# A change to a kernel

A Trainium2 kernel in raw Bass. Each change is traced through the code before it is run; then its result is given, and at the end why.

## The inputs

From the reference program:

~~~python
D_MODEL = 1024
BATCH = 1
SEQ = 256
DEPTH = 2
HEAD_DIM = 64
RET_HEADS = 4
RET_DK = 64
RET_DV = 128
DIL_HEADS = 4
SB_HEADS = 4
MIX_WIDTH = RET_HEADS * RET_DV + DIL_HEADS * HEAD_DIM + SB_HEADS * HEAD_DIM
IN_SIZES = (RET_HEADS * RET_DK, RET_HEADS * RET_DK, RET_HEADS * RET_DV, RET_HEADS * RET_DV,
            DIL_HEADS * HEAD_DIM, DIL_HEADS * HEAD_DIM, DIL_HEADS * HEAD_DIM,
            SB_HEADS * HEAD_DIM, SB_HEADS * HEAD_DIM, SB_HEADS * HEAD_DIM)
IN_WIDTH = sum(IN_SIZES)
D_FF = 2816
BLOCK = 128
RET_CHUNK = 128
WINDOWS = (128, 512, 2048)
DILATIONS = (1, 4, 16)
ROPE_THETA = 10000.0
ALPHA = (2.0 * DEPTH) ** 0.25
BETA = (8.0 * DEPTH) ** -0.25
LN_EPS = 1e-5
GN_EPS = 1e-6
FFN_RES = 0.5
N_MOD = 9
GRID_W = 64
CTX_LEN = 256
N_Q_HEADS = 8
N_KV_HEADS = 2
ATTN_WIDTH = N_Q_HEADS * HEAD_DIM
KV_WIDTH = N_KV_HEADS * HEAD_DIM
Q_BLOCK = 128
POOL_WINDOWS = (2, 4, 8, 16)
N_POOL_GROUPS = 4
POOL_GROUP_DIM = 128
CONV_WIDTH = D_MODEL
CONV_K = 3
def setup_inputs(seed=0):
    out = dict(first_inputs(seed))
    for name, value in second_inputs(seed + 1).items():
        if name != "x":
            out[name + "_2"] = value
    return out
def setup_inputs(seed=0):
    import zlib
    import numpy as np
    out = dict(_drawn_inputs(seed))
    spreads = {}
    factors = {'b_ada': 5.326,
     'ctx_2': 8.0,
     'c_ctx_2': 5.193,
     'b_mod_2': 8.0,
     'q_norm_g_2': 8.0,
     'k_norm_g_2': 8.0,
     'pool_scale_2': 8.0}
    for name, (base, spread) in spreads.items():
        noise = np.random.default_rng([zlib.crc32(name.encode()), seed]).standard_normal(out[name].shape)
        drawn = base * np.exp(spread * noise) if base else spread * noise
        out[name] = __import__('jax').numpy.asarray(drawn.astype(out[name].dtype))
    for name, factor in factors.items():
        out[name] = (out[name] * factor).astype(out[name].dtype)
    return out
~~~

## The kernel

This version passes the check below. Parts that the changes do not touch are left out, as marked.

~~~python
from contextlib import ExitStack
import numpy as np
import concourse.bass as bass
from concourse import mybir
F32 = mybir.dt.float32
R32 = mybir.dt.float32r
ALU = mybir.AluOpType
ACT = mybir.ActivationFunctionType
AX_X = mybir.AxisListType.X
P = 128
S = 256
TT = S // P
D = 1024
KC = D // P
FF = 2816
TILES = FF // P
STEP = 2 * P
PAIRS = (TILES - 2) // 4
# ... lines 19 to 31 left out
RET, DIL, STB = 0, 1, 2
QCOL, KCOL, VCOL, VW = (RQ, DQ, SQ), (RK, DK, SK), (RV, DV, SV), (RDV, HD, HD)
MOD2 = 9 * LAYERS
CTX_ROW = MOD2 + 6 * LAYERS
JOBS = CTX_ROW + 2
FIRST_JOBS = 2
JOBS_LAYER = 3 * PAIRS
assert FIRST_JOBS + LAYERS * JOBS_LAYER == JOBS
# ... lines 40 to 45 stand in the diff
class Steps:
    def __init__(self, sem, names):
        self.s, self.names, self.next = sem, list(names), 0
    def at(self, name, inst=0):
        return inst * len(self.names) + self.names.index(name) + 1
# ... lines 51 to 54 left out
def stack_constants():
# ... lines 56 to 59 left out
    out["ones"] = np.ones((P, P), np.float32)
# ... lines 61 to 87 left out
    row, col = np.repeat(np.arange(S // 64), 64).astype(f32), np.tile(np.arange(64), S // 64).astype(f32)
    ang = np.concatenate([(row[:, None] * f), (col[:, None] * f)], 1).astype(f32).astype(np.float64)
# ... lines 90 to 92 left out
    for g, w in enumerate((2, 4, 8, 16)):
# ... lines 94 to 99 left out
CONSTS = ("ident", "ones", "later", "strict", "decay", "windows", "closed", "rope1")
CONSTS2 = ("pool", "w_grp", "rope2", "qk_gain", "p_scale", "w_router", "conv_w", "slot_no")
def build(nc, A, out):
    with ExitStack() as ctx:
        def sb(name, shape):
            return ctx.enter_context(nc.sbuf_tensor(name, shape, F32))
        def sem(name):
            return ctx.enter_context(nc.semaphore(name))
# ... lines 108 to 111 left out
        mod_rows = nc.dram_tensor("mod_rows", [JOBS, D], F32, kind="Internal").ap()
# ... lines 113 to 125 left out
        gain_row = sb("gain_row", [P, D])
        att_0 = sb("att_0", [P, D])
        mod_acc = sb("mod_acc", [P, D])
        mod_bias = sb("mod_bias", [P, 256])
        mod_out = sb("mod_out", [P, 256])
# ... lines 131 to 136 stand in the diff
        scale_c = sb("scale_c", [P, KC])
        u_scale = sb("u_scale", [P, KC])
        u_shift = sb("u_shift", [P, KC])
        gain_c = sb("gain_c", [P, KC])
        bias_c = sb("bias_c", [P, KC])
# ... lines 142 to 148 left out
        K = {n: sb("k_" + n, list(A[n].shape)) for n in CONSTS}
        qm = sb("qm", [P, 12, S])
        psum = ctx.enter_context(nc.psum_tensor("psum", [P, 8, 512], F32))
# ... lines 152 to 161 left out
        silu_g = part(att_0, 0, 2, S)
        h_now = part(att_0, 512, 2, S)
# ... lines 164 to 173 left out
        att = [part(att_0, 0, 2, 3 * P), y_tok[:, :, 0:3 * P]]
# ... lines 175 to 185 left out
        pooledT = part(att_0, 0, 4, S)
# ... lines 187 to 197 left out
        w_router = part(mod_acc, 0, LAYERS, KC * EXPERTS)
        conv_w = part(mod_acc, 256, KC, 3)
        top8 = mod_acc[:, 300:308]
# ... lines 201 to 216 left out
        pe_cols = sem("first_columns_in_psum")
        s_const2 = sem("constants2_loaded")
        s_x = sem("x_loaded")
        landed = [sem(f"landed{s}") for s in range(SLOTS)]
        first_landed = [sem(f"first_mod_landed{c}") for c in range(8)]
# ... lines 222 to 227 stand in the diff
        cond_made = sem("conditions")
        cond_set = sem("cond_now_set")
        mod_taken = sem("mod_taken")
        mod_stored = sem("mod_stored")
        hi_gu = sem("gate_up_high")
# ... lines 233 to 260 left out
        m_pe = steps("mixer_pe", [f"proj{n}" for n in range(12)] + [f"qk{g}" for g in range(6)] + ["A0", "A1"]
                     + sum([([f"B{b}"] if b < 4 else []) + [f"C{b}"] + ([f"A{b + 2}"] if b < 4 else [])
# ... lines 263 to 288 left out
        STEPS = 2 * PAIRS + 1
        LAYER_FILLS = [STEPS + 1] * 3 + [STEPS] * 3 + [3] + [2] * 5
        fills = [LAYERS * n for n in LAYER_FILLS]
        before = {}
# ... lines 293 to 301 left out
        block = ctx.enter_context(nc.Block())
        @block.sync
        def _(sp):
            def mod_bias_row(job, first=False):
                if not first:
# ... lines 307 to 318 stand in the diff
                    b = 4 * job + c
                    if b == 7:
                        mod_bias_row(1)
                        sp.wait_ge(mod_freed[0], 1)
                    sp.dma_start(part(first_mod[b], 0, 2, D), chunk_of(job, c)).then_inc(first_landed[b], 16)
                    if b == 0:
                        sp.wait_ge(zeroed, 1)
                        mod_bias_row(0, True)
            sp.dma_start(x_tok[:, :, :], A["x"].rearrange("(t p) d -> p t d", p=P)).then_inc(s_x, 16)
            def step_weights(l, k, parity, j, used, between=lambda: None):
                names = ("ffn1_w_gate", "ffn1_w_up", "ffn1_w_down") if k == 0 else ("ffn2_w_gate", "ffn2_w_up", "ffn2_w_down")
                b = 3 * ((parity + k) % 2)
                sp.wait_ge(lo_gu, used)
                for n in range(2):
                    src = A[names[n]][ds(l, 1), :, ds(j * STEP, STEP)]
                    sp.dma_start(part(W[:, b + n, :], 0, KC, STEP), src.rearrange("a (k p) n -> p (a k) n", p=P)
                                 ).then_inc(landed[b + n], 16)
                between()
                sp.wait_ge(lo_d, used)
                src = A[names[2]][ds(l, 1), ds(j * STEP, STEP), :]
                sp.dma_start(part(W[:, b + 2, :], 0, 2, D), src.rearrange("a (k p) n -> p (a k) n", p=P)
                             ).then_inc(landed[b + 2], 16)
            def ffn_stream(l, k):
                base = 1 + l * (2 * TILES) + k * TILES
                step_weights(l, k, 0, 0, max(base - 2, 1))
                if l == 0 and k == 0:
                    sp.wait_ge(mod_freed[1], 4)
                if k == 1:
                    sp.wait_ge(m_pe.s, m_pe.at("out", l))
                with sp.Fori(0, PAIRS) as i:
                    for r in range(2):
                        def chunk(c):
                            mod_chunk(l * JOBS_LAYER + i + (FIRST_JOBS + 2 * PAIRS * k), c)
                        step_weights(l, k, r + 1, i * 2 + (r + 1), base + i * 4 + 2 * r, lambda: chunk(2 * r))
# ... lines 353 to 363 stand in the diff
                        sp.wait_ge(pe_down, l * (2 * TILES) + (1 + TILES))
                    elif s >= 6:
                        last = u - 6 if u < MIX_IN_USES else s
                        sp.wait_ge(m_pe.s, m_pe.at(f"proj{2 * (last // 2) + 1}", l))
                    if u < MIX_IN_USES:
                        g, half = u // 2, u % 2
                        src = A["w_in"][ds(l, 1), 512 * half:512 * half + 512, 512 * g:512 * g + 512]
                        dst = part(W[:, s, :], 0, 4, 512)
                    else:
                        r0 = 256 * (u - MIX_IN_USES)
                        src = A["w_out"][ds(l, 1), r0:r0 + 256, :]
                        dst = part(W[:, s, :], 0, 2, D)
                    sp.dma_start(dst, src.rearrange("a (k p) n -> p (a k) n", p=P)).then_inc(landed[s], 16)
                ffn_stream(l, 1)
            sp.wait_ge(m_pe.s, m_pe.at("out", LAYERS - 1))
            for g in (2, 0, 1, 3, 4):
                s = MIXIN_S[g]
                if g == 1:
                    sp.wait_ge(lo_gu, 1 + FFN_TILES)
                    sp.wait_ge(lo_d, 1 + FFN_TILES)
                sp.dma_start(part(W[:, s, :], 0, KC, 256),
                             A["w_mix_in"][:, 256 * g:256 * g + 256].rearrange("(k p) n -> p k n", p=P)
                             ).then_inc(landed[s], 16)
            def rows_of(w, s, g):
                sp.dma_start(part(W[:, s, :], 0, 2, D), w[256 * g:256 * g + 256, :].rearrange("(k p) n -> p k n", p=P)
                             ).then_inc(landed[s], 16)
            for g in range(4):
                if g == 3:
                    sp.wait_ge(pe_down, 1 + FFN_TILES)
                rows_of(A["w_mix_out"], MIXOUT_S[g], g)
            def expert_slot(layer, e, s):
                if s < KC:
                    for n, w in enumerate((A["w_exp_gate"], A["w_exp_up"])):
                        sp.dma_start(W[:, s, D * n:D * n + D], w[layer, ds(e, 1), P * s:P * s + P, :]
                                     .rearrange("a p n -> p (a n)")).then_inc(landed[s], 16)
                else:
                    r0 = 256 * (s - KC)
                    sp.dma_start(part(W[:, s, :], 0, 2, D), A["w_exp_down"][layer, ds(e, 1), r0:r0 + 256, :]
# ... lines 402 to 404 left out
            def expert_stream(layer, first_wait):
                for s in first_wait:
                    sem_, n = first_wait[s]
                    sp.wait_ge(sem_, n)
                    expert_slot(layer, 0, s)
                with sp.Fori(1, EXPERTS) as e:
                    for s in range(SLOTS):
                        sp.wait_ge(e_pe.s, e_pe.at(slot_use(s), e + (EXPERTS * layer - 1)))
# ... lines 413 to 416 left out
            expert_stream(0, dict(sorted(free.items(), key=lambda f: f[1][1] if f[1][0] is m2_pe.s else -1)))
            for u in range(12):
                sp.wait_ge(e_pe.s, e_pe.at(slot_use(u), EXPERTS - 1))
                c0 = D * (u % 3) + 256 * (u // 3)
                sp.dma_start(part(W[:, u, :], 0, KC, 256), A["w_conv_in"][:, c0:c0 + 256]
                             .rearrange("(k p) n -> p k n", p=P)).then_inc(landed[u], 16)
            for s in range(4):
                sp.wait_ge(cv_pe.s, cv_pe.at(f"f{2 * (s // 3) + 1}"))
                rows_of(A["w_conv_out"], s, s)
# ... lines 426 to 428 left out
            for t in range(TT):
                sp.wait_ge(pn_x, 2 + 2 * 9 + t + 1)
                sp.dma_start(out[P * t:P * t + P, :], x_tok[:, t, :]).then_inc(s_out, 16)
            sp.wait_ge(s_out, 16 * TT)
        @block.gpsimd
        def _(pool):
            pool.memset(mod_bias[:, :], 0.0).then_inc(zeroed, 1)
            pool.dma_start(cvec[:, 0, :, :], A["cvec"]).then_inc(s_cvec, 16)
            def columns(s, row, need=None):
                if s:
                    pool.wait_ge(cols_ready, s)
                if need is not None:
                    pool.wait_ge(mod_stored, need)
                    pool.wait_ge(zeroed, 3)
                for n, dst in enumerate((shift_c, scale_c)):
                    pool.dma_start(dst[:, :], mod_rows[ds(row + n, 1), :].rearrange("a (k p) -> p (a k)", p=P)
                                   ).then_inc(cols_landed, 16)
                if s:
                    for n, dst in (("ln_g", gain_c), ("ln_b", bias_c)):
                        pool.dma_start(dst[:, :], A[n][s - 1:s, :].rearrange("a (k p) -> p (a k)", p=P)).then_inc(cols_landed, 16)
            def gate(s, row, need=None):
                if need is not None:
# ... lines 451 to 453 left out
                pool.dma_start(gate_row[:, :], mod_rows[ds(row, 1), :].to_broadcast([P, D])).then_inc(rows_landed, 16)
            def gain(s):
                if s > 1:
                    pool.wait_ge(x_biased, s - 1)
                pool.dma_start(gain_row[:, :], A["ln_g"][ds(s - 1, 1), :].to_broadcast([P, D])).then_inc(gain_landed, 16)
            def bias(s):
                pool.wait_ge(x_gained, s)
                pool.dma_start(gain_row[:, :], A["ln_b"][ds(s - 1, 1), :].to_broadcast([P, D])).then_inc(lnb_landed, 16)
            def set_cond(job, first=False):
                if not first:
                    pool.wait_ge(mod_freed[1], job * 2)
                pool.tensor_copy(cond_now[:, :, :], cond[:, ds(job, 1), :].rearrange("p a k -> p (a k)").unsqueeze(2)
                                 .to_broadcast([P, KC, 32])).then_inc(cond_set, 1)
            pool.wait_ge(cond_made, 1)
            set_cond(0, True)
            for name in CONSTS:
                pool.dma_start(K[name][:], A[name]).then_inc(s_const, 16)
            set_cond(1)
# ... lines 472 to 491 stand in the diff
            for n in range(2):
                pool.dma_start(ctx_mod[:, n, :], mod_rows[CTX_ROW + n:CTX_ROW + n + 1, :].rearrange("a (k p) -> p (a k)", p=P)
                               ).then_inc(ctx_cols, 16)
            gain(6)
            for n in CONSTS2:
                dst = {"pool": pool_c, "w_grp": w_grp, "rope2": rope2, "qk_gain": qk_gain, "p_scale": p_scale,
                       "w_router": w_router, "conv_w": conv_w, "slot_no": slot_no}[n]
                pool.dma_start(dst, A[n]).then_inc(s_const2, 16)
            pool.wait_ge(tr_pe, 4 * 9)
            pool.memset(qm[:, 4:8, :], 0.0).then_inc(qm_clean, 1)
            for s in range(6, 10):
                row = MOD2 + 3 * (s - 6)
                if s > 6:
                    gain(s)
                gate(s, row + 2)
                if s < 9:
                    columns(s + 1, row + 3)
                bias(s)
            gain(10)
            pool.dma_start(bias_late, A["ln_b"][9:10, :].to_broadcast([P, D])).then_inc(lnb_late, 16)
        @block.tensor
        def _(pe):
            ident = K["ident"]
            def mod_quarter(job, done, c, bank=6, first=None):
                if c == 0:
                    if first is None:
                        pe.wait_ge(mod_taken, job)
                    pe.wait_ge(cond_set, done + 1)
                if first is None:
                    pe.wait_ge(mod_landed[c % 2], job * 32 + 16 * (c // 2 + 1 - 2 * FIRST_JOBS))
                else:
                    pe.wait_ge(first_landed[4 * job + c], 16)
                w = W_mod[:, c % 2, :] if first is None else first_mod[4 * job + c]
                for kk in range(2):
                    for q in range(4):
                        ins = pe.matmul(psum[32 * q:32 * q + 32, bank, 0:256], cond_now[:, 2 * c + kk, :],
# ... lines 528 to 538 stand in the diff
                for b in range(4):
                    for q in range(2):
                        for t in range(TT):
                            if b == 0 and q == 0:
                                pe.wait_ge(*ready(t))
# ... lines 544 to 546 left out
            def turn_tile(ready, t):
                pe.wait_ge(pn_x, ready)
# ... lines 549 to 553 left out
            def turn_tiles(first):
                for t in range(TT):
                    turn_tile(first + t, t)
            def turned(inst):
                if inst in UT_TURNS:
                    pe.wait_ge(tr_first, 1 + UT_TURNS.index(inst))
                pe.wait_ge(tr_act, inst + 2)
                pe.wait_ge(tr_dve, inst + 2)
            def ffn(l, k):
                f0 = 1 + l * (2 * TILES) + k * TILES
                def gate_up(t, i=0):
# ... lines 565 to 567 left out
                    for g in range(2):
                        for n, (w, u) in enumerate(((gu_hi, u_hi), (gu_lo, u_hi), (gu_hi, u_lo))):
# ... lines 570 to 576 left out
                def down(t, i=0):
                    pe.wait_ge(lo_d, f0 + i * 4 + (t + 1))
                    pe.wait_ge(dve_h, f0 + i * 4 + (t + 1))
                    for tt in range(TT):
                        for n, (h_, w) in enumerate(((h_hi, d_hi), (h_hi, d_lo), (h_lo, d_hi))):
# ... lines 582 to 591 left out
                with pe.Fori(0, PAIRS) as i:
                    for t in range(1, 5):
                        gate_up(t + 1, i)
                        if t == 3:
                            mod_sum(l * JOBS_LAYER + i + (FIRST_JOBS + 2 * PAIRS * k))
                        down(t, i)
                down(TILES - 1)
                pe.wait_ge(mod_taken, l * JOBS_LAYER + (FIRST_JOBS + PAIRS + 2 * PAIRS * k))
# ... lines 600 to 613 left out
            def mixer(l):
# ... lines 615 to 619 left out
                for g in range(6):
                    for t in range(TT):
                        n = 2 * g + t
                        if n >= 4:
                            pe.wait_ge(m_act.s, m_act.at(f"ev{n - 4}", l))
                        for kc in range(KC):
                            u = 2 * g + kc // 4
# ... lines 627 to 637 stand in the diff
                        pe.wait_ge(m_act.s, m_act.at(f"ev{8 + g}", l))
                    if g == 0:
                        pe.wait_ge(m_dve.s, m_dve.at("rot0", l))
                    if g == 2:
                        pe.wait_ge(m_dve.s, m_dve.at("rot1", l))
# ... lines 643 to 647 left out
                    for n, col in enumerate((QCOL[kind], KCOL[kind])):
                        for t in range(TT):
                            ins = pe.transpose(psum[:, 4 + g % 4, S * n + P * t:S * n + P * t + P],
                                               proj[:, t, col + P * hb:col + P * hb + P], ident[:, :])
                    ins.then_inc(m_pe.sig(f"qk{g}"), 1)
                def scores(b):
                    kind, hb = ATT[b]
                    for hh in range(2):
                        q, k_ = qm[:, NH * kind + 2 * hb + hh, :], kT[:, 2 * kind + hb, :]
                        bk = psum[:, 4 + 2 * (b % 2) + hh, :]
                        if kind == DIL:
# ... lines 659 to 663 left out
                    ins.then_inc(m_pe.sig(f"A{b}"), 1)
                def second(b):
                    kind, hb = ATT[b]
                    bk = psum[:, 4 + 2 * (b % 2):6 + 2 * (b % 2), :]
                    if kind == DIL:
# ... lines 669 to 672 left out
                    else:
                        pe.wait_ge(m_dve.s, m_dve.at(f"lk{b}", l))
                        for hh in range(2):
                            lk = stb_z[:, hh, :]
                            pe.matmul(bk[:, hh, 0:3 * P], K["later"][:, :], lk, start=True, stop=False, skip_group_check=True)
                            ins = pe.matmul(bk[:, hh, P:S], K["ones"][:, :], lk[:, S:3 * P], start=False, stop=True,
                                            skip_group_check=True)
                    ins.then_inc(m_pe.sig(f"B{b}"), 1)
                def values(b):
                    kind, hb = ATT[b]
                    if kind == DIL:
                        pe.wait_ge(m_act.s, m_act.at(f"PT{b}", l))
                    elif kind == STB:
# ... lines 686 to 688 left out
                    for hh in range(2):
                        h, w = 2 * hb + hh, VW[kind]
                        pT = dil_pT[:, hh, :] if kind == DIL else att[b % 2][:, hh, :]
                        v = proj[:, :, VCOL[kind] + w * h:VCOL[kind] + w * h + w]
                        if kind == RET:
                            o = [psum[:, t, w * h:w * h + w] for t in range(TT)]
                        else:
                            o = [psum[:, 1 + kind, S * t + w * h:S * t + w * h + w] for t in range(TT)]
# ... lines 697 to 699 left out
                    ins.then_inc(m_pe.sig(f"C{b}"), 1)
                for g in (2, 4):
                    pe.wait_ge(m_act.s, m_act.at(f"qk{g}", l))
                pe.wait_ge(m_dve.s, m_dve.at("qk5", l))
                scores(0)
# ... lines 705 to 712 stand in the diff
                    if b == 2:
                        pe.wait_ge(m_dve.s, m_dve.at("y0", l))
                    if b == 3:
                        pe.wait_ge(m_dve.s, m_dve.at("y1", l))
                    values(b)
# ... lines 718 to 724 left out
            for job in range(FIRST_JOBS):
                for c in range(4):
                    mod_quarter(job, job, c, bank=job, first=job)
            pe.wait_ge(s_const, 16 * len(CONSTS))
            for job in range(FIRST_JOBS):
                pe.wait_ge(mod_taken, job + 1)
# ... lines 731 to 784 left out
            for n, src in enumerate((ctx_kv[:, 0, 0:P], ctx_kv[:, 1, 0:P], proj2[:, 0, 512:640], proj2[:, 1, 512:640])):
# ... lines 786 to 807 left out
            for n in range(16):
# ... lines 809 to 813 left out
                for c, v in enumerate((ctx_kv[:, 0, kv:kv + HD], ctx_kv[:, 1, kv:kv + HD],
# ... lines 815 to 830 left out
            def experts(layer):
# ... lines 832 to 853 left out
                def expert(e, first):
# ... lines 855 to 867 left out
                    if first:
# ... lines 869 to 892 left out
                    if first:
                        pe.wait_ge(r_act.s, r_act.at("s6", layer))
                        pe.wait_ge(r_dve.s, r_dve.at("s7", layer))
                    for tt in range(TT):
                        for h in range(2):
                            ins = pe.matmul(psum[:, 2 * tt + h, :], GT[:, P * tt:P * tt + P], R[:, 512 * h:512 * h + 512],
                                            start=first, stop=True, skip_group_check=True)
# ... lines 900 to 926 left out
        def _(act):
            copy = ACT.Identity
            def mod_row(job, row=mod_out):
                act.wait_ge(mod_taken, job + 1)
                act.dma_start(mod_rows[ds(job, 1), :].rearrange("a (h n) -> (a h) n", h=4), row[0:97:32, :]
                              ).then_inc(mod_stored, 16)
# ... lines 933 to 938 left out
            def turn_tiles(inst, s, split=False):
                act.wait_ge(tr_pe, inst * 4 + 3)
                for kc in range(KC // 2):
                    src = psum[:, 6, P * kc:P * kc + P]
                    ins = act.activation(uT[:, kc, P:S], src, copy, bias=u_shift[:, kc:kc + 1], scale=u_scale[:, kc:kc + 1])
# ... lines 944 to 947 left out
            def turn_first(inst, s):
                act.wait_ge(cols_ready, s + 1)
                for kc in range(KC):
# ... lines 951 to 953 left out
                    ins = act.activation(uT[:, kc, 0:P], src, copy, bias=u_shift[:, kc:kc + 1], scale=u_scale[:, kc:kc + 1])
# ... lines 955 to 963 left out
            def weights(l, k, t, i=0):
                q = (t // 2 + k) % 2
                fill0 = l * LAYER_FILLS[3 * q] + (0, (PAIRS + 2, PAIRS)[q])[k]
# ... lines 967 to 978 left out
            def ffn(l, k, then=None):
# ... lines 980 to 994 left out
                with act.Fori(0, PAIRS) as i:
                    for t in range(1, 5):
# ... lines 997 to 999 left out
                        if t == 4:
                            mod_row(l * JOBS_LAYER + i + (FIRST_JOBS + 2 * PAIRS * k))
                high_down(TILES - 1)
                if then is not None:
                    high_gate_up(*then, 0)
                silu(TILES - 1)
                if then is not None:
                    high_gate_up(*then, 1)
            def mixer(l):
                for n in range(12):
# ... lines 1010 to 1019 stand in the diff
                    act.wait_ge(m_pe.s, m_pe.at(f"qk{g}", l))
                    for hh in range(2):
# ... lines 1022 to 1027 stand in the diff
                        for t in range(TT):
                            blk = att[b % 2][:, hh, 0:P] if t == 0 else att[b % 2][:, hh, P:3 * P]
                            ins = act.activation(blk, blk, ACT.Exp, bias=neg_max[:, b // 2, 2 * hh + t:2 * hh + t + 1])
                    ins.then_inc(m_act.sig(f"exp{b}"), 1)
                def logs(b):
                    act.wait_ge(m_dve.s, m_dve.at(f"na{b}", l))
                    act.activation(stb_l, stb_l, ACT.Exp)
                    act.drain()
                    act.activation(stb_l, stb_l, ACT.Ln, bias=K["ones"][:, 0:1]).then_inc(m_act.sig(f"ln{b}"), 1)
# ... lines 1037 to 1040 left out
                def stick(b):
                    act.wait_ge(m_dve.s, m_dve.at(f"s{b}", l))
                    act.activation(att[b % 2], att[b % 2], ACT.Exp).then_inc(m_act.sig(f"a{b}"), 1)
                exps(0)
                logs(1)
# ... lines 1046 to 1056 stand in the diff
            act.wait_ge(s_cvec, 16)
            act.activation(cvec[:, 1, :, :], cvec[:, 0, :, :], ACT.Sigmoid).then_inc(cond_sig, 1)
            for job in range(FIRST_JOBS):
                mod_row(job, first_row[job])
            act.wait_ge(s_const, 16 * len(CONSTS))
# ... lines 1062 to 1078 left out
            act.activation(ctx_mod[:, 1, :], ctx_mod[:, 1, :], copy, bias=K["ones"][:, 0:1])
            act.drain()
            for b in range(4):
# ... lines 1082 to 1084 left out
                for q in range(2):
                    kc = 2 * b + q
                    ins = act.activation(ctx_uT[:, kc, :], psum[:, 4 + b, S * q:S * q + S], copy, bias=ctx_mod[:, 0, kc:kc + 1],
# ... lines 1088 to 1117 left out
            def exp2(n):
                act.wait_ge(m2_dve.s, m2_dve.at(f"max{n}"))
                act.activation(prob[:, n % 2, :], psum[:, 4 + n % 2, :], ACT.Exp, bias=key_max[:, n:n + 1], scale=HD ** -0.5,
# ... lines 1121 to 1129 left out
            def experts(layer):
                act.wait_ge(r_dve.s, r_dve.at("max", layer))
                for t in range(TT):
                    ins = act.activation(routeT[:, t, EXPERTS:2 * EXPERTS], psum[:, 4, EXPERTS * t:EXPERTS * t + EXPERTS], ACT.Exp,
                                         bias=neg_max[:, 0, t:t + 1], accum_out=den[:, t:t + 1])
                ins.then_inc(r_act.sig("exp"), 1)
                for kc in (0, 2, 4, 6):
                    act.wait_ge(r_pe.s, r_pe.at(f"g{kc}", layer))
                    act.activation(xeT[:, kc, 0:P], psum[:, kc, 0:P], copy, bias=u_shift[:, kc:kc + 1], scale=u_scale[:, kc:kc + 1]
                                   ).then_inc(r_act.sig(f"g{kc}"), 1)
                def expert(e, first):
# ... lines 1141 to 1143 left out
                    if first:
                        for kc in (0, 2, 4, 6):
                            act.wait_ge(r_pe.s, r_pe.at(f"s{kc}", layer))
                            act.activation(xeT[:, kc, P:4 * P], psum[:, kc % 4, 0:3 * P], copy, bias=u_shift[:, kc:kc + 1],
# ... lines 1148 to 1166 left out
                act.activation(conv_b[:, fb % 2, :], bk[:, 0:S], copy).then_inc(cv_act.sig(f"f{fb}"), 1)
            norm_turn(9, 12)
            experts(1)
            for t in range(TT):
                root(9, t)
# ... lines 1172 to 1178 stand in the diff
                        dve.drain()
                    if kk == 0 or b == b0:
                        dve.wait_ge(mod_landed[c % 2], job * 32 + 16 * (c // 2 + 1 - 2 * FIRST_JOBS))
                    w = part(W_mod[:, c % 2, :], 0, 2, D)[:, kk, :]
# ... lines 1183 to 1200 stand in the diff
                    dve.wait_ge(*evacuated)
                if s:
                    dve.scalar_tensor_tensor(u_scale[:, :], scale_c[:, :], 1.0, gain_c[:, :], add, mul)
                    dve.scalar_tensor_tensor(u_shift[:, :], scale_c[:, :], 1.0, bias_c[:, :], add, mul)
                    dve.drain()
                    dve.tensor_tensor(u_shift[:, :], u_shift[:, :], shift_c[:, :], add).then_inc(cols_ready, 1)
                else:
                    dve.tensor_copy(u_shift[:, :], psum[:, 2, 0:KC])
                    dve.tensor_scalar(u_scale[:, :], psum[:, 2, KC:2 * KC], 1.0, None, add).then_inc(cols_ready, 1)
# ... lines 1210 to 1216 left out
            def turn_tiles(inst, split=False):
                dve.wait_ge(tr_pe, inst * 4 + 4)
                for kc in range(KC // 2, KC):
                    src = psum[:, 7, P * (kc % 4):P * (kc % 4) + P]
                    ins = dve.tensor_scalar(uT[:, kc, P:S], src, u_scale[:, kc:kc + 1], u_shift[:, kc:kc + 1], mul, add)
                if split:
                    dve.wait_ge(tr_first, 1 + UT_TURNS.index(inst))
# ... lines 1224 to 1239 left out
            def plus_bias(s):
                dve.wait_ge(lnb_landed, s * 16)
                for t in range(TT):
                    ins = dve.tensor_tensor(x_tok[:, t, :], x_tok[:, t, :], gain_row[:, :], add)
                ins.then_inc(x_biased, 1)
            def norm(s, summed, alpha, res, eps, last=False):
                dve.wait_ge(rows_landed, s * 16 + 16)
                if res is not None:
                    dve.tensor_scalar(gate_row[:, :], gate_row[:, :], 1.0, res, add, mul)
# ... lines 1249 to 1255 left out
                def moments(t):
                    dve.drain()
                    dve.scalar_tensor_tensor(tmp[:, t, :], x_tok[:, t, :], alpha, tmp[:, t, :], mul, add)
# ... lines 1259 to 1264 left out
                    dve.tensor_scalar(inv[:, t:t + 1], mv[:, t, 1:2], eps, None, add).then_inc(pn_var, 1)
                def scaled(t):
                    dve.wait_ge(pn_sqrt, 2 * s + t + 1)
                    dve.reciprocal(inv[:, t:t + 1], rstd[:, t:t + 1])
                    if last:
                        dve.scalar_tensor_tensor(tmp[:, t, :], tmp[:, t, :], mv[:, t, 0:1], gain_row[:, :], sub, mul)
                        dve.drain()
                        dve.scalar_tensor_tensor(x_tok[:, t, :], tmp[:, t, :], inv[:, t:t + 1], bias_late[:, :], mul, add
# ... lines 1273 to 1292 left out
            def ffn(l, k, then=None):
# ... lines 1294 to 1313 left out
                    times_gain(s)
                hidden(0)
                with dve.Fori(0, PAIRS) as i:
                    for t in range(1, 5):
                        low_gate_up(l, k, t + 1, i)
# ... lines 1319 to 1329 stand in the diff
                if then is not None:
                    low_gate_up(*then, 0)
                hidden(TILES - 1)
                if then is not None:
                    low_gate_up(*then, 1)
            def rotate(l, kind, table):
                for t in range(TT):
                    if t:
                        dve.drain()
                    x = proj[:, t, QCOL[kind]:QCOL[kind] + 512]
                    x4, a4, b4 = (part(v, 0, 2 * NH, 2, 32) for v in (x, rope_a, rope_b))
                    c_, s_ = (K["rope1"][:, 2 * table + n, t, :] for n in range(2))
                    dve.tensor_tensor(a4, x4, c_.unsqueeze(1).unsqueeze(1).to_broadcast([P, 2 * NH, 2, 32]), mul)
                    s8 = s_.unsqueeze(1).to_broadcast([P, 2 * NH, 32])
                    for n in range(2):
                        dve.tensor_tensor(b4[:, :, n, :], x4[:, :, 1 - n, :], s8, mul)
                    dve.drain()
                    dve.tensor_tensor(x4[:, :, 0, :], a4[:, :, 0, :], b4[:, :, 0, :], sub)
# ... lines 1348 to 1362 stand in the diff
                    dve.wait_ge(m_pe.s, m_pe.at(f"qk{g}", l))
                    for hh in range(2):
# ... lines 1365 to 1370 stand in the diff
                    return x.unsqueeze(1).to_broadcast([P, 2, n])
                def maxima(b):
                    dve.wait_ge(m_pe.s, m_pe.at(f"A{b}", l))
                    a, closed = att[b % 2], K["closed"]
                    dve.scalar_tensor_tensor(a[:, :, 0:P], pair(b)[:, :, 0:P], HD ** -0.5, both(closed[:, P:S], P), mul, add)
                    dve.scalar_tensor_tensor(a[:, :, P:3 * P], pair(b)[:, :, P:3 * P], HD ** -0.5, both(closed[:, :], S), mul, add)
# ... lines 1377 to 1380 left out
                def weighted(b):
                    dve.wait_ge(m_act.s, m_act.at(f"exp{b}", l))
                    for hh in range(2):
                        a, d = att[b % 2][:, hh, :], den[:, 4 * (b // 2) + 2 * hh:4 * (b // 2) + 2 * hh + 2]
                        dve.scalar_tensor_tensor(a[:, 0:P], a[:, 0:P], 1.0, K["windows"][:, P:S], mul, mul, accum_out=d[:, 0:1])
                        ins = dve.scalar_tensor_tensor(a[:, P:3 * P], a[:, P:3 * P], 1.0, K["windows"][:, :], mul, mul,
# ... lines 1387 to 1399 left out
                def neg_abs(b):
                    dve.wait_ge(m_pe.s, m_pe.at(f"A{b}", l))
# ... lines 1402 to 1404 left out
                def mask_own(x):
                    dve.tensor_tensor(x[:, :, 0:P], x[:, :, 0:P], both(K["strict"][:, :], P), mul)
                    return dve.tensor_tensor(x[:, :, S:3 * P], x[:, :, S:3 * P], both(K["strict"][:, :], P), mul)
# ... lines 1408 to 1414 left out
                def sticks(b):
                    dve.wait_ge(m_pe.s, m_pe.at(f"B{b}", l))
                    dve.tensor_tensor(att[b % 2], att[b % 2], pair(b), add).then_inc(m_dve.sig(f"s{b}"), 1)
# ... lines 1418 to 1425 left out
                def decayed(b):
                    dve.wait_ge(m_pe.s, m_pe.at(f"A{b}", l))
                    h = 2 * ATT[b][1]
                    dve.tensor_tensor(att[b % 2][:, :, 0:S], pair(b)[:, :, 0:S], K["decay"][:, h:h + 2, :], mul)
                    dve.tensor_tensor(att[b % 2][:, :, S:3 * P], pair(b)[:, :, S:3 * P], K["decay"][:, h:h + 2, 0:P], mul
                                      ).then_inc(m_dve.sig(f"r{b}"), 1)
                maxima(0)
                neg_abs(1)
                weighted(0)
                keeps(1)
# ... lines 1436 to 1442 stand in the diff
                stick_out(1)
# ... lines 1444 to 1450 stand in the diff
                stick_out(3)
                dve.wait_ge(m_pe.s, m_pe.at("C5", l))
                for t in range(TT):
                    for h in range(NH):
                        dve.bn_stats(stats[:, NH * t + h, :], psum[:, t, RDV * h:RDV * h + RDV])
# ... lines 1456 to 1459 left out
                dve.tensor_scalar(rstd[:, :], mv[:, :, 1], GN_EPS, None, add).then_inc(m_dve.sig("gn_var"), 1)
# ... lines 1461 to 1472 left out
            for sem_ in (hi_gu, hi_d, lo_gu, lo_d, pe_gu, pe_down, act_silu, dve_h, tr_act, tr_dve, pe_mod):
# ... lines 1474 to 1477 left out
            for n, (a, b) in enumerate(((0, MOD2), (MOD2, CTX_ROW), (CTX_ROW, JOBS))):
# ... lines 1479 to 1481 left out
            for job in range(FIRST_JOBS):
                mod_row(job, (mod_freed[1], 2 * job + 2), job, first_row[job])
# ... lines 1484 to 1486 left out
            dve.wait_ge(mod_stored, 16 * FIRST_JOBS)
# ... lines 1488 to 1521 left out
            for t in range(TT):
                dve.tensor_reduce(ms[:, t, :], part(squares[:, t, :], 0, 12, HD), AX_X, add)
            dve.drain()
            dve.tensor_scalar(ms, ms, 1.0 / HD, NORM_EPS, mul, add).then_inc(m2_dve.sig("sq"), 1)
# ... lines 1526 to 1537 left out
            for t in range(TT):
# ... lines 1539 to 1548 left out
                ins = dve.tensor_tensor(x[:, :, :, 1], a[:, :, :, 1], b[:, :, :, 1], add)
# ... lines 1550 to 1574 left out
            def experts(layer):
# ... lines 1576 to 1598 left out
                dve.tensor_tensor_scan(route[X, 3, :], route[X, 1, :], route[X, 1, :], 0.0, add, ALU.max)
# ... lines 1600 to 1608 left out
                for kc in (1, 3, 5, 7):
                    dve.wait_ge(r_pe.s, r_pe.at(f"g{kc}", layer))
                    dve.tensor_scalar(xeT[:, kc, 0:P], psum[:, kc, 0:P], u_scale[:, kc:kc + 1], u_shift[:, kc:kc + 1], mul, add
# ... lines 1612 to 1614 left out
                def expert(e, first):
# ... lines 1616 to 1625 left out
                    if first:
                        for kc in (1, 3, 5, 7):
                            dve.wait_ge(r_pe.s, r_pe.at(f"s{kc}", layer))
                            dve.tensor_scalar(xeT[:, kc, P:4 * P], psum[:, kc % 4, 0:3 * P], u_scale[:, kc:kc + 1],
                                              u_shift[:, kc:kc + 1], mul, add).then_inc(r_dve.sig(f"s{kc}"), 1)
# ... lines 1631 to 1649 left out
            for fb in range(KC):
# ... lines 1651 to 1655 left out
                for j in (1, 2):
                    dve.drain()
                    dve.scalar_tensor_tensor(conv_z[:, q, :], conv_s[:, q, j:j + S], conv_w[:, fb, j:j + 1], conv_z[:, q, :], mul, add)
# ... lines 1659 to 1666 left out
def kernel(**inputs):
# ... lines 1668 to 1684 left out
    mod_b = g["b_mod_2"].reshape(12, D)
    a["mod_b"] = np.concatenate([g["b_ada"].reshape(MOD2, D), mod_b, mod_b[0:2]])
# ... lines 1687 to 1697 left out
    aps = {k[3:]: nc.dram_tensor(k, v.shape, mybir.dt.from_np(v.dtype), kind="ExternalInput").ap() for k, v in a.items()}
    out = nc.dram_tensor("out", (S, D), F32, kind="ExternalOutput").ap()
# ... lines 1700 to 1702 left out
~~~

## The check

Each version is built for the chip and then run in the instruction-level simulator with its race detector on. The run must end, and the outputs must be finite and agree with the reference within bounds. A version can fail by a data race, a semaphore race, a deadlock, NaN or inf, wrong values, a read of memory that it has not written, or a refusal by the build. The simulator fills memory that was never written with NaN and refuses most reads of bytes that still belong to an earlier tile.

## Change 1, to the kernel above

~~~diff
--- before.py
+++ after.py
@@ -40,6 +40,8 @@
 MIX_IN_USES = IN_W * D // (P * 2048)
 MIX_USES = MIX_IN_USES + D * D // (P * 2048)
 MIX_S = tuple(6 + u % 6 for u in range(MIX_IN_USES)) + (0, 1, 2, 6)
+MIX_SUMS = (2, 4, 6, 8, 11)
+MIX_CHUNKS = {2: (0, 2), 6: (2, 10), 8: (10, 14), 10: (14, 18), 12: (18, 20)}
 SLOTS = 12
 UT_TURNS = [0, 1, 3, 4, 5, 7, 9, 10, 11, 12]
 ATT = [(DIL, 0), (STB, 0), (DIL, 1), (STB, 1), (RET, 0), (RET, 1)]
@@ -131,6 +133,8 @@
         first_row = [mod_out, mod_acc[:, 0:256]]
         cond = sb("cond", [P, JOBS, KC])
         cond_now = sb("cond_now", [P, KC, 32])
+        mix_bias = [mod_bias, cond_now[:, :, :].rearrange("p k n -> p (k n)")]
+        mix_acc = [mod_acc, att_0]
         cvec = sb("cvec_sb", [P, 2, 3, KC])
         ctx_mod = cvec[:, 0, 0:2, :]
         shift_c = sb("shift_c", [P, KC])
@@ -222,6 +226,7 @@
         mod_landed = [sem(f"mod_landed{s}") for s in range(2)]
         mod_freed = [sem(f"mod_freed{s}") for s in range(2)]
         bias_landed = sem("mod_bias_landed")
+        odd_bias = sem("odd_mixer_bias_landed")
         zeroed = sem("zeroed")
         cond_sig = sem("cond_sigmoid")
         pe_mod = sem("mod_acc_summed")
@@ -307,12 +312,19 @@
                     sp.wait_ge(mod_taken, job)
                 sp.dma_start(mod_bias[0:97:32, :], A["mod_b"][ds(job, 1), :].rearrange("a (h n) -> (a h) n", h=4)
                              ).then_inc(bias_landed, 16)
+            def mix_bias_row(job, n):
+                sp.wait_ge(mod_taken, job - 1 if n else job)
+                sp.dma_start(mix_bias[n % 2][0:97:32, :], A["mod_b"][job:job + 1, :].rearrange("a (h n) -> (a h) n", h=4)
+                             ).then_inc(odd_bias if n % 2 else bias_landed, 16)
             def chunk_of(job, c):
                 return A["mod_w"][ds(job, 1), 256 * c:256 * c + 256, :].rearrange("a (k p) n -> p (a k) n", p=P)
-            def mod_chunk(job, c):
+            def mod_chunk(job, c, row=None):
                 sp.wait_ge(mod_freed[c % 2], 2 * job + c // 2)
                 if c == 3:
-                    mod_bias_row(job)
+                    if row is None:
+                        mod_bias_row(job)
+                    else:
+                        mix_bias_row(job, row)
                 sp.dma_start(part(W_mod[:, c % 2, :], 0, 2, D), chunk_of(job, c)).then_inc(mod_landed[c % 2], 16)
             for job in range(FIRST_JOBS):
                 for c in range(4):
@@ -353,11 +365,13 @@
                         chunk(2 * r + 1)
             for l in range(LAYERS):
                 ffn_stream(l, 0)
+                def mix_chunks(first, end):
+                    for n in range(first, end):
+                        mod_chunk(l * JOBS_LAYER + (FIRST_JOBS + PAIRS + n // 4), n % 4, n // 4)
                 for u in range(MIX_USES):
                     s = MIX_S[u]
-                    if u >= 6:
-                        for c in (2 * (u % 2), 2 * (u % 2) + 1):
-                            mod_chunk(l * JOBS_LAYER + (FIRST_JOBS + PAIRS + (u - 6) // 2), c)
+                    if u in MIX_CHUNKS:
+                        mix_chunks(*MIX_CHUNKS[u])
                     if u < 2:
                         sp.wait_ge(pn_x, l * 6 + 2)
                     elif u < 6:
@@ -472,20 +486,14 @@
             pool.memset(qm[:, 0:6, :], 0.0).then_inc(zeroed, 1)
             pool.memset(qm[:, 6:12, :], 0.0).then_inc(zeroed, 1)
             for l in range(LAYERS):
-                mix_job = l * JOBS_LAYER + (FIRST_JOBS + PAIRS)
                 for k in range(3):
                     s = 3 * l + k
                     if s:
                         gain(s)
                         bias(s)
                     gate(s, 9 * l + 3 * k + 2, 16 * (9 * l + 3 * k + 3))
-                    if k == 1:
-                        for j in range(1, PAIRS):
-                            set_cond(mix_job + j)
                     if s < 5:
                         columns(s + 1, 9 * l + 3 * k + 3, 16 * (9 * l + 3 * k + 5))
-                    if k == 0:
-                        set_cond(mix_job)
             pool.dma_start(ctx_tok, A["ctx"].rearrange("(t p) d -> p t d", p=P)).then_inc(s_ctx, 16)
             columns(6, MOD2, 16 * (MOD2 + 2))
             pool.wait_ge(mod_stored, 16 * JOBS)
@@ -528,11 +536,11 @@
                                         part(w, 0, 2, D)[:, kk, 256 * q:256 * q + 256],
                                         start=(c == 0 and kk == 0), stop=(c == 3 and kk == 1), skip_group_check=True)
                 ins.then_inc(mod_freed[c % 2], 1)
-            def mod_sum(job, bank=6):
+            def mod_sum(job, bank=6, acc=mod_acc):
                 pe.wait_ge(mod_freed[1], job * 2 + 2)
                 pe.wait_ge(mod_taken, job)
                 for q in range(4):
-                    ins = pe.matmul(psum[32 * q:32 * q + 32, bank, 0:256], K["ones"][:, 0:32], mod_acc[:, 256 * q:256 * q + 256],
+                    ins = pe.matmul(psum[32 * q:32 * q + 32, bank, 0:256], K["ones"][:, 0:32], acc[:, 256 * q:256 * q + 256],
                                     start=True, stop=True, skip_group_check=True)
                 ins.then_inc(pe_mod, 1)
             def turn(src, ready):
@@ -627,11 +635,10 @@
                             s = slot(u) if kc % 4 == 0 else MIX_S[u]
                             ins = pe.matmul(psum[:, 4 + n % 4, :], uT[:, kc, P * t:P * t + P],
                                             part(W[:, s, :], 0, 4, 512)[:, kc % 4, :], start=(kc == 0), stop=(kc == KC - 1))
-                            if kc == 3 and 1 <= g <= 3:
-                                mod_quarter(l * JOBS_LAYER + (FIRST_JOBS + PAIRS + g - 1), l * PAIRS + (FIRST_JOBS + g - 1), 2 * t, bank=0)
                         ins.then_inc(m_pe.sig(f"proj{n}"), 1)
-                        if 1 <= g <= 3:
-                            mod_quarter(l * JOBS_LAYER + (FIRST_JOBS + PAIRS + g - 1), l * PAIRS + (FIRST_JOBS + g - 1), 2 * t + 1, bank=0)
+                        if n in MIX_SUMS:
+                            row = MIX_SUMS.index(n)
+                            mod_sum(l * JOBS_LAYER + (FIRST_JOBS + PAIRS + row), 0, mix_acc[row % 2])
                 for g in range(6):
                     kind, hb = g // 2, g % 2
                     if g < 4:
@@ -705,8 +712,6 @@
                 scores(1)
                 for b in range(6):
                     if b < 4:
-                        for c in (2 * (b % 2), 2 * (b % 2) + 1):
-                            mod_quarter(l * JOBS_LAYER + (FIRST_JOBS + PAIRS + 3 + b // 2), l * PAIRS + (FIRST_JOBS + 3 + b // 2), c, bank=0)
                         second(b)
                     if b == 4:
                         pe.wait_ge(mod_taken, l * JOBS_LAYER + (FIRST_JOBS + 2 * PAIRS))
@@ -1010,10 +1015,11 @@
                     act.wait_ge(m_pe.s, m_pe.at(f"proj{n}", l))
                     act.activation(proj[:, n % 2, 512 * (n // 2):512 * (n // 2) + 512], psum[:, 4 + n % 4, :], copy
                                    ).then_inc(m_act.sig(f"ev{n}"), 1)
-                    if n % 2 and 1 < n < 8:
-                        mod_row(l * JOBS_LAYER + (FIRST_JOBS + PAIRS + n // 2 - 1))
+                    if n in (5, 7, 9):
+                        mod_row(l * JOBS_LAYER + (FIRST_JOBS + PAIRS + (n - 5) // 2))
                 act.drain()
                 act.activation(proj[:, :, RG:RG + 512], proj[:, :, RG:RG + 512], ACT.Silu).then_inc(m_act.sig("silu_g"), 1)
+                mod_row(l * JOBS_LAYER + (FIRST_JOBS + PAIRS + 3))
                 for g in (0, 2, 4):
                     kind, hb = g // 2, g % 2
                     bk = psum[:, 4 + g % 4, :]
@@ -1022,6 +1028,7 @@
                         rows_ = slice(64 * hh, 64 * hh + 64)
                         act.activation(qm[rows_, NH * kind + 2 * hb + hh, :], bk[rows_, 0:S], copy)
                     act.activation(kT[:, 2 * kind + hb, :], bk[:, S:2 * S], copy).then_inc(m_act.sig(f"qk{g}"), 1)
+                mod_row(l * JOBS_LAYER + (FIRST_JOBS + PAIRS + 4))
                 def exps(b):
                     act.wait_ge(m_dve.s, m_dve.at(f"max{b}", l))
                     for hh in range(2):
@@ -1046,11 +1053,9 @@
                 p_turned(0)
                 exps(2)
                 stick(1)
-                mod_row(l * JOBS_LAYER + (FIRST_JOBS + PAIRS + 3))
                 p_turned(2)
                 logs(3)
                 stick(3)
-                mod_row(l * JOBS_LAYER + (FIRST_JOBS + PAIRS + 4))
                 act.wait_ge(m_dve.s, m_dve.at("gn_var", l))
                 act.activation(rstd[:, :], rstd[:, :], ACT.Sqrt).then_inc(m_act.sig("gn_sqrt"), 1)
                 turn(l * 4 + 2)
@@ -1172,7 +1177,7 @@
         @block.vector
         def _(dve):
             mul, add, sub = ALU.mult, ALU.add, ALU.subtract
-            def mod_blocks(job, done, b0, b1):
+            def mod_blocks(job, done, b0, b1, acc=mod_acc):
                 for b in range(b0, b1):
                     c, kk = b // 2, b % 2
                     if b:
@@ -1183,18 +1188,21 @@
                     col = cond[:, ds(job, 1), b:b + 1].rearrange("p a k -> p (a k)")
                     if b == 0:
                         dve.wait_ge(pe_mod, done + 1)
-                        ins = dve.tensor_scalar(mod_acc[:, :], w, col, None, mul)
+                        ins = dve.tensor_scalar(acc[:, :], w, col, None, mul)
                     else:
-                        ins = dve.scalar_tensor_tensor(mod_acc[:, :], w, col, mod_acc[:, :], mul, add)
+                        ins = dve.scalar_tensor_tensor(acc[:, :], w, col, acc[:, :], mul, add)
                     if kk:
                         ins.then_inc(mod_freed[c % 2], 1)
-            def mod_row(job, ready, bank=6, row=None):
+            def mod_row(job, ready, bank=6, row=None, bias=mod_bias, odd=0):
                 dve.wait_ge(*ready)
-                dve.wait_ge(bias_landed, job * 16 + 16)
+                if bias is mod_bias:
+                    dve.wait_ge(bias_landed, job * 16 + (16 - 16 * odd))
+                else:
+                    dve.wait_ge(odd_bias, 16 * odd)
                 if row is None:
                     dve.wait_ge(mod_stored, job * 16)
                     row = mod_out
-                dve.tensor_tensor(row[:, :], psum[:, bank, 0:256], mod_bias[:, :], add).then_inc(mod_taken, 1)
+                dve.tensor_tensor(row[:, :], psum[:, bank, 0:256], bias[:, :], add).then_inc(mod_taken, 1)
             def columns(s, evacuated=None):
                 dve.wait_ge(*((cols_landed, s * 64) if s else (pe_cols, 1)))
                 if evacuated is not None:
@@ -1319,11 +1327,11 @@
                         low_down(t, i)
                         hidden(t, i)
                         job = l * JOBS_LAYER + i + (FIRST_JOBS + 2 * PAIRS * k)
-                        done = l * (2 * PAIRS) + i + PAIRS * k
+                        done = l * JOBS_LAYER + i + 2 * PAIRS * k
                         if t < 4:
                             mod_blocks(job, done, 3 * t - 3, min(3 * t, KC))
                         else:
-                            mod_row(job, (pe_mod, done + 2))
+                            mod_row(job, (pe_mod, done + 2), odd=2 * l + 2 * k)
                 low_down(TILES - 1)
                 if s:
                     plus_bias(s)
@@ -1348,15 +1356,27 @@
                     ins = dve.tensor_tensor(x4[:, :, 1, :], a4[:, :, 1, :], b4[:, :, 1, :], add)
                 ins.then_inc(m_dve.sig(f"rot{table}"), 1)
             def mixer(l):
+                def mixer_blocks(n):
+                    job = l * JOBS_LAYER + (FIRST_JOBS + PAIRS + n)
+                    mod_blocks(job, job - FIRST_JOBS - (1 if n else 0), 0, KC, mix_acc[n % 2])
                 def mixer_row(n):
                     job = l * JOBS_LAYER + (FIRST_JOBS + PAIRS + n)
-                    mod_row(job, (mod_freed[1], job * 2 + 2), bank=0)
-                for table, (kind, group) in enumerate(((RET, 0), (DIL, 3))):
+                    mod_row(job, (pe_mod, job - FIRST_JOBS + 2), 0, None, mix_bias[n % 2], 2 * l + (n + 1) // 2)
+                def rotated(table, kind, group):
                     dve.drain()
                     dve.wait_ge(m_act.s, m_act.at(f"ev{2 * group + 1}", l))
                     rotate(l, kind, table)
-                    for n in ((0, 1), (2,))[table]:
-                        mixer_row(n)
+                mixer_blocks(0)
+                mixer_blocks(1)
+                rotated(0, RET, 0)
+                mixer_row(0)
+                mixer_blocks(2)
+                mixer_row(1)
+                mixer_blocks(3)
+                mixer_row(2)
+                rotated(1, DIL, 3)
+                mixer_blocks(4)
+                mixer_row(3)
                 for g in (1, 3, 5):
                     kind, hb = g // 2, g % 2
                     bk = psum[:, 4 + g % 4, :]
@@ -1365,6 +1385,7 @@
                         rows_ = slice(64 * hh, 64 * hh + 64)
                         dve.tensor_copy(qm[rows_, NH * kind + 2 * hb + hh, :], bk[rows_, 0:S])
                     dve.tensor_copy(kT[:, 2 * kind + hb, :], bk[:, S:2 * S]).then_inc(m_dve.sig(f"qk{g}"), 1)
+                mixer_row(4)
                 def pair(b):
                     return psum[:, 4 + 2 * (b % 2):6 + 2 * (b % 2), 0:3 * P]
                 def both(x, n):
@@ -1436,7 +1457,6 @@
                 maxima(2)
                 dil_out(0)
                 sticks(1)
-                mixer_row(3)
                 stick_mask(1)
                 weighted(2)
                 neg_abs(3)
@@ -1444,7 +1464,6 @@
                 keeps(3)
                 dil_out(2)
                 sticks(3)
-                mixer_row(4)
                 decayed(4)
                 stick_mask(3)
                 decayed(5)
~~~

### Trace

1. The hunks in order.
- Constants: `MIX_SUMS`, `MIX_CHUNKS` (SP schedule).
- `mix_bias` = `mod_bias` and a flat `cond_now`. `mix_acc` = `mod_acc` and `att_0`. New semaphore `odd_bias`.
- SP: `mix_bias_row`, `mod_chunk(row)`, and a new chunk order among the mixer weights.
- Pool: the `set_cond` calls for the mixer jobs go.
- PE: `mod_sum(acc)`. The mixer `mod_quarter` calls go, and five sums into bank 0 come.
- ACT: five `mod_row` stores move.
- DVE: `mod_blocks(acc)`, `mod_row(bias, odd)`, a new `done`, and `mixer_blocks`/`mixer_row` moved ahead of the attention.

2. Numbers. PAIRS = (22-2)/4 = 5, JOBS_LAYER = 15, LAYERS = 2, JOBS = 32. Mixer jobs are 7..11 in layer 0 and 22..26 in layer 1. IN_W is 3072, so MIX_IN_USES = 12 and MIX_USES = 16. The ranges (0,2), (2,10), (10,14), (14,18), (18,20) cover chunks 0..19 once each, and every key is below 16.

3. Do the landing counts hold? Job 7, c=0 waits `mod_landed[0]` for 224+16*(1-4) = 176. Jobs 2..6 give 160 and this load 16. Each load first waits `mod_freed[c % 2]` for `2*job + c//2`; `mod_blocks` raises it once per c, twice per job and slot, as the quarters did. Job 12 needs 24 and jobs 0..11 give 24. One load per slot is in flight, so no partial count from another DMA can fill the wait.

4. `pe_mod` starts from one increment: job 2 waits `done + 1` = 1 before any sum. Every job from 2 on now has a sum, so the FFN `done` is job-2: `l*JOBS_LAYER + i + 2*PAIRS*k`. Job 12 waits 11 = 1+10 sums. Mixer n=0 waits 6 (five FFN sums). n=1 waits 6 and uses `att_0`. n=2 (job 9) waits 7, which is job 7's sum of `mod_acc`. n=3 waits 8, job 8's sum of `att_0`. n=4 waits 9, job 9's sum. Each accumulator is overwritten only after its own previous sum. Rows wait `job - FIRST_JOBS + 2`: job 7 waits 7 = 1+6, job 11 waits 11 = 1+10. All agree.

5. Bias counts. `bias_landed` misses the two odd rows per layer. Job 7, odd=0: 128, eight rows 0..7. Job 9, odd=1: 144, nine rows (0..7 and 9). Job 11, odd=2: 160. Job 12 with `odd=2*l+2*k`=2: 176, eleven rows of thirteen. Job 17 (l=1, k=0), odd=2: 256, sixteen rows. `odd_bias`: n=1 waits 16, n=3 waits 32; layer 1 waits 48 and 64. `bias is mod_bias` holds for even n because the list holds that object.

6. Can a bias row be overwritten early? Job 9's row waits `mod_taken` 8, which is job 7's read of `mod_bias`. Job 10's waits 9, job 8's read of `cond_now`. Job 11's waits 10, job 9's read. Job 12 waits 12. Job 8's waits 7, where the last reader of `cond_now` is PE in first job 1; SP's earlier `mod_freed[1]` >= 4 follows those matmuls, and the pool's second copy precedes them through `cond_set`. No pool writer of `cond_now` remains.

7. Does the flat `cond_now` bring unwritten bytes? KC*32 = 256 columns, all 128 partitions written by `set_cond`. The DMA replaces rows 0, 32, 64, 96; other rows keep finite values, and ACT stores only `row[0:97:32, :]`. The sum fills all four 32-partition quadrants. The add has one PSUM input and one SBUF input, which VectorE may take.

8. `att_0` as accumulator: 1024 columns, whole. Earlier contents are `silu_g` and `h_now`, FFN temporaries; the norm before the mixer depends on the last down product, which depends on them. The next user is `att[0]`, first written in `maxima(0)` after `mixer_row(4)`, and `mixer_row(3)` waited for the last sum of `att_0`. `att[1]` lies in `y_tok`. The locations of `rope_a` and `rope_b` are left out; `rotated(0)` runs while `att_0` holds job 8's unsummed data and possibly while `mod_acc` is read. No printed line places them in either.

9. Bank 0. `mod_sum` waits `mod_taken` >= job, so the prior row has been read before the next write. RET values write bank 0 at b=4 only after `mod_taken` 12. DIL and STB values use banks 2 and 3. The first sum follows proj2, after the norm output needed by `uT`, hence after bank 0's FFN result was consumed.

10. Deadlock, walked with all engines.
- SP chunks 0,1 need freed 14, given by the FFN.
- Before u=6, chunks 2..9 need DVE through job 8, which waits only for landings and `pe_mod` 6.
- PE has u 0..5 for proj0..5. The sum of job 7 after proj2 lets row 0 run after ev1. The sum of job 8 after proj4 needs taken 8: met.
- ACT at n=5 stores job 7, so row 1's `mod_stored` 128 is met.
- Blocks 2 needs chunks 10,11, issued after u=6,7, which wait for proj1 only. Chunk 11's bias waits for taken 8.
- PE after proj6 waits freed[1] 20 and taken 9: both reachable without proj7.

11. Middle and last turns. At u=8,9 SP waits proj3. Chunks 14,15 need blocks 3 begun, after row 1, and bias 10 needs taken 9. ACT stores job 8 at n=7, giving row 2's 144; PE's sum of job 10 after proj8 then has taken 10. ACT stores job 9 at n=9, giving row 3's 160. Blocks 4 follows `rotated(1)`, which needs ev7, and chunks 18,19 come at u=12 after u=11, which waits proj5. The sum of job 11 after proj11 needs taken 11, row 3. ACT's store of job 10 follows `silu_g` and gives row 4's 176. ACT's last store waits for row 4, which follows `qk5` on DVE; PE's qk5 needs ev13-type waits only under `g < 4` and the group 1 evacuation, never that store. No cycle.

12. Neighbours on DVE. `mod_blocks` drains before each b>0, so the read of `acc` after its write is ordered. b=0 of the next block set goes to the other accumulator, or to one whose PE sum was waited for. `rotated` keeps its drain. `mod_out` is rewritten only after `mod_stored` reaches job*16, with one store outstanding.

13. Pool. Removing `set_cond` leaves `gate`, `columns` and `gain` with their own waits. `columns(2, ...)` needs eight stores, met by ACT at n=5. PE's `cond_set` waits remain only in the first jobs, values 1 and 2, both still signalled.

14. Weighing. Counts, buffer turnover and the cross-engine order all close on printed lines. The riskiest new access is PE's read of `att_0` for jobs 8 and 10 against DVE's reuse; the `pe_mod` waits of `mixer_blocks(3)` and `mixer_row(3)` close it. What remains is an alias in left-out lines. The forecast is that the version passes.

Verdict before the run: it passes the check (chance of passing: 86 in 100).

### Result

The version passed the check. It also gave the right result on a Trainium2 chip.

## Why change 1 passed

A near version failed with a semaphore race:

~~~text
SemaphoreRace: DVE (I-6237) waits for semaphore $129 mod_bias_landed >= 128, which can be met by SP (I-173) (incremented it to 128) and also by SP (I-183) (incremented it to 144): on hardware the wait may pass after either.
~~~

From that version to this one:

~~~diff
--- before.py
+++ after.py
@@ -227,4 +227,5 @@
         mod_freed = [sem(f"mod_freed{s}") for s in range(2)]
         bias_landed = sem("mod_bias_landed")
+        odd_bias = sem("odd_mixer_bias_landed")
         zeroed = sem("zeroed")
         cond_sig = sem("cond_sigmoid")
@@ -315,5 +316,5 @@
                 sp.wait_ge(mod_taken, job - 1 if n else job)
                 sp.dma_start(mix_bias[n % 2][0:97:32, :], A["mod_b"][job:job + 1, :].rearrange("a (h n) -> (a h) n", h=4)
-                             ).then_inc(bias_landed, 16)
+                             ).then_inc(odd_bias if n % 2 else bias_landed, 16)
             def chunk_of(job, c):
                 return A["mod_w"][ds(job, 1), 256 * c:256 * c + 256, :].rearrange("a (k p) n -> p (a k) n", p=P)
@@ -1193,7 +1194,10 @@
                     if kk:
                         ins.then_inc(mod_freed[c % 2], 1)
-            def mod_row(job, ready, bank=6, row=None, bias=mod_bias):
+            def mod_row(job, ready, bank=6, row=None, bias=mod_bias, odd=0):
                 dve.wait_ge(*ready)
-                dve.wait_ge(bias_landed, job * 16 + 16)
+                if bias is mod_bias:
+                    dve.wait_ge(bias_landed, job * 16 + (16 - 16 * odd))
+                else:
+                    dve.wait_ge(odd_bias, 16 * odd)
                 if row is None:
                     dve.wait_ge(mod_stored, job * 16)
@@ -1328,5 +1332,5 @@
                             mod_blocks(job, done, 3 * t - 3, min(3 * t, KC))
                         else:
-                            mod_row(job, (pe_mod, done + 2))
+                            mod_row(job, (pe_mod, done + 2), odd=2 * l + 2 * k)
                 low_down(TILES - 1)
                 if s:
@@ -1358,5 +1362,5 @@
                 def mixer_row(n):
                     job = l * JOBS_LAYER + (FIRST_JOBS + PAIRS + n)
-                    mod_row(job, (pe_mod, job - FIRST_JOBS + 2), 0, None, mix_bias[n % 2])
+                    mod_row(job, (pe_mod, job - FIRST_JOBS + 2), 0, None, mix_bias[n % 2], 2 * l + (n + 1) // 2)
                 def rotated(table, kind, group):
                     dve.drain()
~~~

The easiest place to break is the mixer's bias rows. For job 8, `sp.wait_ge(mod_taken, job - 1 if n else job)` waits for 7, so its DMA may be issued before DVE has taken job 7. The near version put both on `bias_landed`. DVE's wait for `mod_bias_landed >= 128` (8 rows times 16, job 7's row) could be met by the increment to 128 or the one to 144, likely jobs 7 and 8.

Here `.then_inc(odd_bias if n % 2 else bias_landed, 16)` gives each buffer its own semaphore. The next load on `bias_landed` is job 9's, which waits for `mod_taken` 8, after job 7's row add. The next on `odd_bias` is job 10's, which waits for 9, after job 8's. So one bias DMA per semaphore is in flight. The thresholds follow: 128, 144, 160 for jobs 7, 9, 11, then 176 for job 12; 16 and 32 for jobs 8 and 10.

The message gives the deciding rule. The Trainium skill's page on DMA agrees: two DMAs in flight on one semaphore can fill the count early, so each in-flight slot needs its own. Harm from the near version on a chip: not run.

The trace in hindsight. The forecast was right. Steps 5 and 6 came nearest: they count both semaphores correctly and show that each bias buffer is taken before its reload. Neither says that job 8's load, waiting for 7, can be issued before DVE has taken job 7, which is why a second semaphore is used here. Step 14 ranks `att_0` as the riskiest access and leaves this out.

Step 11 is false in "ev13-type waits": `ev{8 + g}` under `g < 4` gives ev8 to ev11. Its finding of no cycle stands.

Step 4's "starts from one increment" rested on left-out lines, as did step 8's places of `rope_a` and `rope_b`. The pass supports the first and shows no fault from such an alias.

To carry over. When a change gives a DMA stream a second buffer and relaxes the wait before issue, check whether two loads can now be in flight on one semaphore while a wait counts only the first; if so, one cure is to give each buffer its own, with every later threshold recounted.
